# A change to a kernel

A Trainium2 kernel in raw Bass for eight cores. Each change is traced through the code before it is run; then its result is given, and at the end why.

## The inputs

From the reference program:

~~~python
D_MODEL = 2048
BATCH = 1
SEQ = 8192
DEPTH = 1
CHUNK = 64
SGU_BLOCK = 128
D_A = 2048
G_A = 8
DG_A = D_A // G_A
D_B = 2048
CONV_W = 31
D_FF = 5632
PLE_DIM = 256
IN_COLS = 2 * D_A + 2 * D_B + 2 * D_MODEL
EPS = 1e-6
def setup_inputs(seed: int = 0) -> dict:
    key = jax.random.key(seed)
    ks = iter(jax.random.split(key, 40))
    L = DEPTH
    def w(shape, fan_in):
        return jax.random.normal(next(ks), shape, jnp.float32) * fan_in ** -0.5
    def gain(shape):
        return 1.0 + 0.05 * jax.random.normal(next(ks), shape, jnp.float32)
    def bias(shape):
        return 0.02 * jax.random.normal(next(ks), shape, jnp.float32)
    return {
        "x": jax.random.normal(next(ks), (BATCH, SEQ, D_MODEL), jnp.float32),
        "p": jax.random.normal(next(ks), (DEPTH, BATCH, SEQ, PLE_DIM), jnp.float32),
        "ffn1_norm": gain((L, D_MODEL)),
        "ffn1_w_gate": w((L, D_MODEL, D_FF), D_MODEL),
        "ffn1_w_up": w((L, D_MODEL, D_FF), D_MODEL),
        "ffn1_w_down": w((L, D_FF, D_MODEL), D_FF),
        "mix_norm": gain((L, D_MODEL)),
        "w_in": w((L, D_MODEL, IN_COLS), D_MODEL),
        "sgu_ln_g": gain((L, D_A)),
        "sgu_ln_b": bias((L, D_A)),
        "sgu_w": w((L, G_A, SGU_BLOCK, SGU_BLOCK), SGU_BLOCK) * 0.5,
        "sgu_b": 1.0 + 0.05 * jax.random.normal(next(ks), (L, G_A, SGU_BLOCK), jnp.float32),
        "w_a_proj": w((L, D_A, D_MODEL), D_A),
        "dw_w": w((L, CONV_W, D_B), CONV_W),
        "dw_b": bias((L, D_B)),
        "conv_ln_g": gain((L, D_B)),
        "conv_ln_b": bias((L, D_B)),
        "w_b_proj": w((L, D_B, D_MODEL), D_B),
        "w_out": w((L, D_MODEL, D_MODEL), D_MODEL),
        "ffn2_norm": gain((L, D_MODEL)),
        "ffn2_w_gate": w((L, D_MODEL, D_FF), D_MODEL),
        "ffn2_w_up": w((L, D_MODEL, D_FF), D_MODEL),
        "ffn2_w_down": w((L, D_FF, D_MODEL), D_FF),
        "ple_norm": gain((L, D_MODEL)),
        "w_ple_gate": w((L, D_MODEL, D_MODEL), D_MODEL),
        "w_ple_proj": w((L, PLE_DIM, D_MODEL), PLE_DIM),
        "final_norm": gain((D_MODEL,)),
    }
~~~

## The kernel

This version passes the check below. Parts that the changes do not touch are left out, as marked.

~~~python
import numpy as np
from contextlib import ExitStack
import concourse.bass as bass
import concourse.mybir as mybir
from concourse.bass_utils import run_bass_kernel_spmd
F32 = mybir.dt.float32
BF16 = mybir.dt.bfloat16
ALU = mybir.AluOpType
AF = mybir.ActivationFunctionType
D = 2048
FF = 5632
T = 1024
TN = 512
HN = 32
NDC = 16
# ... lines 16 to 19 left out
NS = 6
V_F1, V_MIX, V_SG, V_SB, V_DWB, V_CG, V_CB, V_F2, V_PLE, V_FIN = range(10)
NV = 10
A, B, H = 0, 1, 2
SLICES = [(0, 16), (16, 32), (32, 44)]
DG0S = (0, 16)
class Marks:
# ... lines 27 to 32 left out
    def ev(self, sem, event, frees=()):
        n = self.count.get(sem, 0) + 1
        self.count[sem] = n
        self.value[sem, event] = n
        for buf in frees:
            self.freed[buf] = (sem, n)
        return 1
    def at(self, sem, event):
        return self.value.get((sem, event), 1)
class Slots:
    def __init__(self, name, n, marks):
        self.name, self.n, self.marks = name, n, marks
        self.where = {}
# ... lines 46 to 50 left out
    def take(self, use):
        i = self.k % self.n
        self.k += 1
        before = self.holder[i]
        self.holder[i] = use
        self.where[use] = i
        self.holder_before[use] = before
        return i, None if before is None else self.marks.freed.get((self.name, before), (None, 1))
class Walked:
    def then_inc(self, sem, n):
        return self
    def wait_ge(self, sem, n):
        return self
# ... lines 64 to 67 left out
def glu_units(i, halo):
    js = list(range(SLICES[i][0] // 2, SLICES[i][1] // 2))
    xs = (A, H, B) if halo else (A, B)
# ... lines 71 to 77 left out
def down_units(i, halo):
    xs = (A, H, B) if halo else (A, B)
    normal = 3 if i == 2 else 8
    for q in range(normal):
        for x in xs:
            yield x, q
    for q in range(normal, 8):
        for x in xs[:-1]:
            yield x, q
    for q in range(normal, 8):
        yield B, q
def wo_units():
    for lo, hi in ((0, 3), (3, 8)):
        for x in (A, B):
            for q in range(lo, hi):
                yield x, q
def ple_units():
    for lo, hi in ((0, 8), (8, 16)):
        for x in (A, B):
            for dc in range(lo, hi):
# ... lines 98 to 113 stand in the diff
    def din(name, shape):
        return nc.dram_tensor(name, shape, F32, kind="ExternalInput").ap()
    xT = din("xT", [D, T])
    xh = din("xh", [D, HN])
# ... lines 118 to 124 left out
    for nm, nt, nk in (("f1g", 22, 16), ("f1u", 22, 16), ("f1d", 16, 16), ("f1e", 8, 12), ("win", 48, 16),
                       ("wa", 8, 16), ("wb", 8, 16), ("wo", 8, 16),
                       ("f2g", 22, 16), ("f2u", 22, 16), ("f2d", 16, 16), ("f2e", 8, 12),
                       ("wpg", 8, 16)):
        wd[nm] = din(nm, [nt, 128, nk * 256])
    wpp_d = din("wpp", [128, 2 * D])
    oT = nc.dram_tensor("oT", [D, T], F32, kind="ExternalOutput").ap()
    hsp = nc.dram_tensor("hsp", [128, 2 * NDC * TN], F32, kind="Internal").ap()
# ... lines 133 to 138 left out
    def sb(name, shape, dt):
        return st.enter_context(nc.sbuf_tensor(name, shape, dt))
    def sem(name):
        return st.enter_context(nc.semaphore(name))
    h = sb("h", [128, 2, NDC, TN], F32)
    xn = sb("xn", [128, 2, NDC, TN], BF16)
    ring = sb("ring", [128, NS, 4096], BF16)
    G = sb("G", [128, 16896], BF16)
    hh = sb("hh", [128, NDC, HN], F32)
    ztail = sb("ztail", [128, NDC, HN], BF16)
    tmp = sb("tmp", [128, 4, TN], F32)
    tmd = sb("tmd", [128, TN], F32)
    tmph = sb("tmph", [128, 4, 2 * HN], F32)
    sq = sb("sq", [128, 4, TN], BF16)
    ident = sb("ident", [128, 128], BF16)
    rs = sb("rs", [128, 2, TN], F32)
    rstdh = sb("rstdh", [128, HN], F32)
# ... lines 156 to 161 stand in the diff
    Cc = sb("Cc", [128, NDC, 128], F32)
    hmask = sb("hmask_sb", [128, 1], F32)
    vstats = sb("vstats", [128, 4, 4, 6], F32)
    vmv = sb("vmv", [128, 4, 2], F32)
    vrs = sb("vrs", [128, 4], F32)
    vnm = sb("vnm", [128, 4], F32)
    ps = st.enter_context(nc.psum_tensor("ps", [128, 8, 512], F32))
# ... lines 169 to 171 left out
    R1 = h[:, A, :, :]
    vtm = h[:, A, :, :].rearrange("p (t a) n -> p t (a n)", t=4)
    hB = h[:, B, :, :].rearrange("p k n -> p (k n)").bitcast(BF16)
    vhat = hB[:, 0:8192].rearrange("p (t c) -> p t c", c=D)
    ya = hB[:, 8192:16384].rearrange("p (k n) -> p k n", n=TN)
    m = [G[:, p * 8192:(p + 1) * 8192].rearrange("p (k n) -> p k n", n=TN) for p in range(2)]
    yb = [m[1], xn[:, A, :, :]]
# ... lines 179 to 185 left out
    ev, at = marks.ev, marks.at
# ... lines 187 to 189 left out
    sqs = Slots("sq", 4, marks)
# ... lines 191 to 196 left out
    w_ld = [sem("w_ld%d" % i) for i in range(NS)]
# ... lines 198 to 200 left out
    consts_ok = sem("consts_ok")
    ident_ok = sem("ident_ok")
    wm_masked = sem("wm_masked")
# ... lines 204 to 209 stand in the diff
    xnh_ok = sem("xnh_ok")
    gate_ok = sem("gate_ok")
# ... lines 212 to 228 left out
    y_ok = sem("y_ok")
# ... lines 230 to 237 left out
    def weight_order():
        def ffn(s):
            for i, (f0, f1) in enumerate(SLICES):
                for j in range(f0 // 2, f1 // 2):
                    yield s + "g", j
                    yield s + "u", j
                for q in range(8):
                    yield (s + "d", i * 8 + q) if i < 2 else (s + "e", q)
        yield from ffn("f1")
        for p in range(2):
            for j in range(8):
                yield "win", 8 + j
            for j in range(8):
                yield "win", 24 + j
                yield "win", 16 + j
            for j in range(8):
                yield "win", j
            for j in range(8):
                yield "win", 32 + j
                yield "wa", j
            for j in range(8):
                yield "win", 40 + j
                yield "wb", j
        for j in range(8):
            yield "wo", j
        yield from ffn("f2")
        for j in range(8):
            yield "wpg", j
    order = list(weight_order())
    def nk_of(t):
# ... lines 268 to 276 stand in the diff
        def bank(use):
            b, freed = banks.take(use)
# ... lines 279 to 281 left out
        def weight(key):
            if key not in have:
                t = tile[0]
                tile[0] += 1
                e.wait_ge(w_ld[t % NS], 16 * (t // NS + 1))
                have[key] = t
            return have[key], wview(have[key])
        def mms(out, lhs, rhs, nk, first=True, ready=None):
            for k in range(nk):
                if ready is not None:
                    e.wait_ge(xn_ok, at(xn_ok, (ready[0], ready[1], k)))
# ... lines 293 to 303 stand in the diff
            i = sqs.where.get((s, H), 0)
            for dc in range(NDC):
# ... lines 306 to 314 stand in the diff
                    tu, wu = weight((s, "u", j))
                    if x == H:
# ... lines 317 to 319 left out
                        for c, (wt, fl) in enumerate(((wg, 0), (wg, 1), (wu, 0), (wu, 1))):
# ... lines 321 to 324 left out
                    for fl in range(2):
                        f = 2 * j + fl
                        for kind, t, wt in (("gate", tg, wg), ("up", tu, wu)):
                            use = (s, kind, x, f)
                            b = bank(use)
# ... lines 330 to 341 stand in the diff
                    if x == H:
                        if q == 0:
                            e.wait_ge(g_ok, at(g_ok, (s, H, f1 // 2 - 1)))
# ... lines 345 to 350 left out
                    if q == 0:
                        e.wait_ge(g_ok, at(g_ok, (s, x, f1 - 1)))
                    for l in range(2):
                        dc = 2 * q + l
                        use = (s, "down", i, x, dc)
# ... lines 356 to 367 stand in the diff
            e.wait_ge(z_ok, at(z_ok, (p, c)))
            for k0 in DG0S:
                j = dgs.where.get((p, c, k0), 0)
                e.wait_ge(dgd_ok, at(dgd_ok, (p, c, k0)))
                e.wait_ge(dga_ok, at(dga_ok, (p, c, k0)))
                for k in range(k0, min(k0 + 16, CW)):
# ... lines 374 to 389 stand in the diff
                t1, _ = weight((p, "v", 2 * cb + 1))
                s0 = t0 % NS
                wt = ring[:, s0:s0 + 2, :].rearrange("p s (k n) -> p s k n", n=256)
                for tb in range(4):
                    use = (p, "v", tb, cb)
                    b = bank(use)
# ... lines 396 to 404 stand in the diff
                ta, wta = weight((p, "glu_a", c // 2))
# ... lines 406 to 409 left out
                if halo:
                    if c == 0:
                        e.wait_ge(xnh_ok, at(xnh_ok, "mix"))
                    b = bank((p, "glu_h", c))
                    for n, wt in enumerate((wtb, wta)):
                        ins = mms(ps[:, b, n * HN:(n + 1) * HN], lambda k: wt[:, k, l * 128:(l + 1) * 128],
                                  lambda k: xnh[:, k, :], NDC, n == 0)
# ... lines 417 to 426 stand in the diff
                b = bank((p, "s", c))
                for tb in range(4):
                    if c == 0:
                        e.wait_ge(vhat_ok, at(vhat_ok, (p, tb)))
                    ins = e.matmul(ps[:, b, tb * 128:(tb + 1) * 128], vhat[:, tb, c * 128:(c + 1) * 128],
                                   wmT[:, c // 2, :], start=(tb == 0), stop=True, skip_group_check=True)
                ins.then_inc(mm_ok, ev(mm_ok, (p, "s", c)))
                b = bank((p, "u", c))
# ... lines 435 to 441 stand in the diff
                    for l in range(2):
# ... lines 443 to 452 left out
                    for l in range(2):
                        use = (p, "mixp", side, 2 * j + l)
                        b = bank(use)
# ... lines 456 to 462 stand in the diff
                    e.wait_ge(m_ok, at(m_ok, (x, 2, NDC - 1)))
                for l in range(2):
                    dc = 2 * q + l
                    use = ("wo", x, dc)
# ... lines 467 to 477 stand in the diff
                use = ("pg", x, dc)
                b = bank(use)
# ... lines 480 to 497 stand in the diff
            for gl in range(4):
# ... lines 499 to 513 stand in the diff
            if freed:
                e.wait_ge(freed[0], freed[1])
            return i
        def sq_take(use):
            i, freed = sqs.take(use)
            if freed:
# ... lines 520 to 525 stand in the diff
            i = sq_take((s, H))
# ... lines 527 to 533 stand in the diff
            e.activation(rstdh[:, :], ps[:, banks.where.get((s, "stath"), 0), 0:HN], AF.Sqrt, bias=EPS).then_inc(
                std_ok, ev(std_ok, (s, H), [("bank", (s, "stath"))]))
        def silu(s, x, f):
            use = (s, "gate", x, f)
            i = tmp_take(use)
            e.wait_ge(mm_ok, at(mm_ok, use))
            e.activation(tmp[:, i, :], ps[:, banks.where[use], :], AF.Silu).then_inc(
                gate_ok, ev(gate_ok, use, [("bank", use)]))
        def ffn(s, nxt):
            halo = s == "f1"
            for i in range(3):
                for n, (x, j) in enumerate(glu_units(i, halo)):
                    if x == H:
                        use = (s, "h", j)
                        k, freed = tmphs.take(use)
                        if freed:
                            e.wait_ge(freed[0], freed[1])
                        e.wait_ge(mm_ok, at(mm_ok, use))
                        e.activation(tmph[:, k, :], ps[:, banks.where[use], 0:2 * HN], AF.Silu).then_inc(
                            gate_ok, ev(gate_ok, use))
                        continue
                    for fl in range(2):
                        silu(s, x, 2 * j + fl)
                        if s == "f1" and i == 0 and n == 0:
                            for dc in range(8 * fl, 8 * fl + 8):
                                if dc % 4 == 0:
                                    e.wait_ge(x_ld[B][dc // 4], 16)
                                square(s, B, dc)
                        if s == "f1" and i == 0 and n == 1 and fl == 0:
                            std(s, B)
            for x, q in down_units(2, halo):
                if x == H:
                    if q == 7:
                        e.wait_ge(hh_ok, at(hh_ok, (s, 2, 7)))
                        square_h(nxt)
                else:
                    for dc in (2 * q, 2 * q + 1):
                        e.wait_ge(h_ok, at(h_ok, (s, 2, x, dc)))
                        square(nxt, x, dc)
                if q == 7 and x == (H if halo else A):
                    std(nxt, A)
                    if halo:
                        std_h(nxt)
            std(nxt, B)
        def diagonals(p, c):
            for k0 in DG0S:
# ... lines 580 to 582 left out
                for k in range(k0 + 1, min(k0 + 16, CW), 2):
                    ins = e.activation(dg[p][:, j, k - k0, :], ident[:, :], AF.Identity, scale=dww[:, c, k:k + 1])
# ... lines 585 to 592 stand in the diff
            use = (p, "glu_b", c)
            i = tmp_take(use)
            e.wait_ge(mm_ok, at(mm_ok, use))
            e.activation(tmp[:, i, :], ps[:, banks.where[use], :], AF.Sigmoid).then_inc(
# ... lines 597 to 600 left out
            if p == 0:
# ... lines 602 to 606 left out
                e.activation(tmph[:, i, 0:HN], ps[:, banks.where[use], 0:HN], AF.Sigmoid).then_inc(
                    gate_ok, ev(gate_ok, use))
                e.wait_ge(z_ok, at(z_ok, (p, c)))
                e.activation(ztail[:, c, :], zt[p][:, zi, TN:TN + HN], AF.Copy).then_inc(ztail_ok, ev(ztail_ok, c))
            else:
                e.wait_ge(ztail_ok, at(ztail_ok, c))
                e.activation(zt[p][:, zi, 0:HN], ztail[:, c, :], AF.Copy).then_inc(zh_ok, ev(zh_ok, (p, c)))
        def mix(p):
            for cb in range(4):
                for tb in range(4):
                    use = (p, "v", tb, cb)
                    if p == 0 and cb == 0:
                        e.wait_ge(h_sp[A][tb], 16)
                    if p == 1 and cb == 0:
                        e.wait_ge(m_ok, at(m_ok, (0, 2, 4 * tb + 3)))
                    e.wait_ge(mm_ok, at(mm_ok, use))
                    e.activation(vtm[:, tb, cb * 512:(cb + 1) * 512], ps[:, banks.where[use], :], AF.Copy).then_inc(
                        v_ok, ev(v_ok, use, [("bank", use)]))
            e.wait_ge(vmv_ok, at(vmv_ok, (p, 3)))
            e.activation(vrs[:, :], vmv[:, :, 1], AF.Sqrt, bias=EPS).then_inc(vsd_ok, ev(vsd_ok, p))
            for c in range(NDC):
                if c >= 1:
                    diagonals(p, c - 1)
                if c >= 2:
                    conv_squares(p, c - 2)
                glu(p, c)
                if c < 4:
                    if c == 0:
                        e.wait_ge(vnm_ok, at(vnm_ok, p))
                    if p == 0 and c % 2 == 0:
                        e.wait_ge(h_sp[B][c // 2], 16)
                    e.activation(vhat[:, c, :], vtm[:, c, :], AF.Identity, bias=vnm[:, c:c + 1],
                                 scale=vrs[:, c:c + 1]).then_inc(vhat_ok, ev(vhat_ok, (p, c)))
# ... lines 640 to 646 stand in the diff
            for c in range(NDC):
                e.wait_ge(yn_ok, at(yn_ok, (p, c)))
                e.activation(yb[p][:, c, :], R1[:, c, :], AF.Silu, bias=vecs[:, V_CB, c:c + 1],
                             scale=vecs[:, V_CG, c:c + 1]).then_inc(yb_ok, ev(yb_ok, (p, c)))
            e.wait_ge(ya_ok, at(ya_ok, (p, NDC - 1)))
            for side in (0, 1):
                for dm in range(NDC):
                    use = (p, "mixg", side, dm)
                    i = tmp_take(use)
                    e.wait_ge(mm_ok, at(mm_ok, use))
                    e.activation(tmp[:, i, :], ps[:, banks.where[use], :], AF.Sigmoid).then_inc(
                        gate_ok, ev(gate_ok, use, [("bank", use)]))
        def wo():
            for x, q in wo_units():
                for dc in (2 * q, 2 * q + 1):
                    e.wait_ge(h_ok, at(h_ok, ("wo", x, dc)))
                    square("f2", x, dc)
                if (x, q) == (A, 7):
                    std("f2", A)
            std("f2", B)
        def ple():
            units = list(ple_units())
            for n, (x, dc) in enumerate(units):
                use = ("pg", x, dc)
                i = tmp_take(use)
                e.wait_ge(mm_ok, at(mm_ok, use))
                e.activation(tmp[:, i, :], ps[:, banks.where[use], :], AF.Sigmoid).then_inc(
                    gate_ok, ev(gate_ok, use, [("bank", use)]))
                if n:
                    xx, dd = units[n - 1]
                    e.wait_ge(h_ok, at(h_ok, ("ple", xx, dd)))
                    square("fin", xx, dd)
                if (x, dc) == (B, 10):
                    std("fin", A)
            e.wait_ge(h_ok, at(h_ok, ("ple", B, NDC - 1)))
            square("fin", B, NDC - 1)
            std("fin", B)
        for dc in range(NDC):
            if dc % 4 == 0:
                e.wait_ge(x_ld[A][dc // 4], 16)
            square("f1", A, dc)
        e.wait_ge(cst, 80)
        square_h("f1")
        std("f1", A)
        std_h("f1")
        ffn("f1", "mix")
        mix(0)
        mix(1)
        wo()
        ffn("f2", "ple")
        ple()
    def dve_prog(e):
        def recip(s, x):
            e.wait_ge(std_ok, at(std_ok, (s, x)))
            e.reciprocal(rs[:, x, :], rs[:, x, :]).then_inc(rstd_ok, ev(rstd_ok, (s, x)))
# ... lines 702 to 714 left out
        def product(s, x, f):
            gate, up = (s, "gate", x, f), (s, "up", x, f)
            e.wait_ge(gate_ok, at(gate_ok, gate))
            e.wait_ge(mm_ok, at(mm_ok, up))
            e.tensor_tensor(gbuf[:, f % 16, x, :], tmp[:, tmps.where[gate], :], ps[:, banks.where[up], :],
                            ALU.mult).then_inc(g_ok, ev(g_ok, (s, x, f), [("bank", up), ("tmp", gate)]))
        def ffn(s, vi, nxt, vn):
            halo = s == "f1"
            for i in range(3):
# ... lines 724 to 752 left out
                for x, q in down_units(i, halo):
                    if x == H:
                        use = (s, "dh", i, q)
                        e.wait_ge(mm_ok, at(mm_ok, use))
                        e.scalar_tensor_tensor(hh[:, 2 * q:2 * q + 2, :],
                                               ps[:, banks.where[use], 0:2 * HN].rearrange("p (k n) -> p k n", n=HN),
                                               0.5, hh[:, 2 * q:2 * q + 2, :], ALU.mult, ALU.add).then_inc(
                            hh_ok, ev(hh_ok, (s, i, q), [("bank", use)]))
                        continue
                    for dc in (2 * q, 2 * q + 1):
                        use = (s, "down", i, x, dc)
                        e.wait_ge(mm_ok, at(mm_ok, use))
                        e.scalar_tensor_tensor(h[:, x, dc, :], ps[:, banks.where[use], :], 0.5, h[:, x, dc, :],
                                               ALU.mult, ALU.add).then_inc(
# ... lines 767 to 786 left out
        def conv_out(p, c):
# ... lines 788 to 791 left out
            e.tensor_scalar(R1[:, c, :], ps[:, banks.where[use], :], vecs[:, V_DWB, c:c + 1], None,
                            ALU.add).then_inc(y_ok, ev(y_ok, (p, c), [("bank", use)]))
        def glu(p, c):
# ... lines 795 to 797 left out
            if p == 0:
# ... lines 799 to 802 left out
                e.scalar_tensor_tensor(zt[p][:, zi, 0:HN], ps[:, banks.where[use], HN:2 * HN], hmask[:, 0:1],
                                       tmph[:, tmphs.where[use], 0:HN], ALU.mult, ALU.mult).then_inc(
# ... lines 805 to 812 left out
        def mix(p):
            n = 0
            for cb in range(4):
                for tb in range(4):
                    e.wait_ge(v_ok, at(v_ok, (p, "v", tb, cb)))
                    e.bn_stats(vstats[:, tb, cb, :], vtm[:, tb, cb * 512:(cb + 1) * 512]).then_inc(
                        vstat_ok, ev(vstat_ok, (p, tb, cb)))
                    if p == 0:
                        if n == 0:
                            recip("mix", B)
                        elif n <= 8:
                            xns("mix", V_MIX, B, 2 * n - 2, 2 * n)
                    n += 1
            for tb in range(4):
                e.wait_ge(vstat_ok, at(vstat_ok, (p, tb, 3)))
                e.bn_aggr(vmv[:, tb, :], vstats[:, tb, :, :].rearrange("p a b -> p (a b)")).then_inc(
                    vmv_ok, ev(vmv_ok, (p, tb)))
# ... lines 830 to 844 left out
            for c in range(NDC):
# ... lines 846 to 851 left out
                e.scalar_tensor_tensor(tmp[:, i, :].rearrange("p (t i) -> p t i", i=128),
                                       ps[:, banks.where[use], :].rearrange("p (t i) -> p t i", i=128),
                                       vecs[:, V_SG, c:c + 1], Cc[:, c:c + 1, :].to_broadcast([128, 4, 128]),
                                       ALU.mult, ALU.add).then_inc(s_ok, ev(s_ok, (p, c), [("bank", use)]))
                for l in range(ln, ln + count):
                    e.tensor_tensor(R1[:, l, :], R1[:, l, :], rs[:, 1, :], ALU.subtract).then_inc(
# ... lines 858 to 864 left out
                e.tensor_tensor(ya[:, c, :], tmp[:, i, :], ps[:, banks.where[use], :], ALU.mult).then_inc(
                    ya_ok, ev(ya_ok, (p, c), [("bank", use)]))
                for l in range(ln, ln + count):
# ... lines 868 to 870 left out
                    e.tensor_tensor(R1[:, l, :], R1[:, l, :], rs[:, 0, :], ALU.mult).then_inc(
                        yn_ok, ev(yn_ok, (p, l)))
                ln += count
                if c == 0:
# ... lines 875 to 881 stand in the diff
                if c == 1:
                    e.wait_ge(std_ok, at(std_ok, (p, "conv")))
                    e.reciprocal(rs[:, 0, :], rs[:, 0, :]).then_inc(rstd_ok, ev(rstd_ok, (p, "conv")))
            for side in (0, 1):
                for dm in range(NDC):
                    gate, use = (p, "mixg", side, dm), (p, "mixp", side, dm)
                    e.wait_ge(gate_ok, at(gate_ok, gate))
                    e.wait_ge(mm_ok, at(mm_ok, use))
                    i = tmps.where[gate]
                    if side == 0:
                        e.tensor_tensor(R1[:, dm, :], tmp[:, i, :], ps[:, banks.where[use], :], ALU.mult).then_inc(
                            m_ok, ev(m_ok, (p, 0, dm), [("bank", use), ("tmp", gate)]))
                    else:
                        e.tensor_tensor(tmp[:, i, :], tmp[:, i, :], ps[:, banks.where[use], :], ALU.mult).then_inc(
                            m_ok, ev(m_ok, (p, 1, dm), [("bank", use)]))
                        e.wait_ge(m_ok, at(m_ok, (p, 1, dm)))
                        e.tensor_tensor(m[p][:, dm, :], tmp[:, i, :], R1[:, dm, :], ALU.add).then_inc(
                            m_ok, ev(m_ok, (p, 2, dm), [("tmp", gate)]))
        def wo():
            for x, q in wo_units():
                for dc in (2 * q, 2 * q + 1):
                    use = ("wo", x, dc)
                    if dc % 4 == 0:
                        e.wait_ge(h_ld[x][dc // 4], 16)
                    e.wait_ge(mm_ok, at(mm_ok, use))
                    e.tensor_tensor(h[:, x, dc, :], h[:, x, dc, :], ps[:, banks.where[use], :], ALU.add).then_inc(
                        h_ok, ev(h_ok, ("wo", x, dc), [("bank", use)]))
                    if x == B and dc >= 6:
                        norm_a("f2", V_F2, dc - 6)
        def final(x, lo, hi):
            e.wait_ge(rstd_ok, at(rstd_ok, ("fin", x)))
            for dc in range(lo, hi):
# ... lines 914 to 916 left out
                e.scalar_tensor_tensor(outs[:, n % 8, :], h[:, x, dc, :], vecs[:, V_FIN, dc:dc + 1], rs[:, x, :],
                                       ALU.mult, ALU.mult).then_inc(o_ok, ev(o_ok, (x, dc)))
        def ple():
            recip("ple", B)
            for n, (x, dc) in enumerate(ple_units()):
                gate, use = ("pg", x, dc), ("pp", x, dc)
                i = tmps.where[gate]
                e.wait_ge(gate_ok, at(gate_ok, gate))
                e.wait_ge(mm_ok, at(mm_ok, use))
                e.tensor_tensor(tmp[:, i, :], tmp[:, i, :], ps[:, banks.where[use], :], ALU.mult).then_inc(
                    pg_ok, ev(pg_ok, (x, dc), [("bank", use)]))
                e.wait_ge(pg_ok, at(pg_ok, (x, dc)))
                e.tensor_tensor(h[:, x, dc, :], h[:, x, dc, :], tmp[:, i, :], ALU.add).then_inc(
                    h_ok, ev(h_ok, ("ple", x, dc), [("tmp", gate)]))
                if n < 6:
                    xns("ple", V_PLE, B, 3 * n, min(3 * n + 3, NDC))
                if n == 26:
                    recip("fin", A)
                if n >= 27:
                    final(A, 0 if n == 27 else 3 * (n - 27) + 1, 3 * (n - 27) + 4)
            recip("fin", B)
            final(B, 0, NDC)
# ... lines 939 to 944 stand in the diff
        for half in range(2):
            use = ("cc", half)
            e.wait_ge(mm_ok, at(mm_ok, use))
            for gl in range(4):
                g = half * 4 + gl
                for c in (2 * g, 2 * g + 1):
                    e.scalar_tensor_tensor(Cc[:, c, :], ps[:, banks.where[use], gl * 128:(gl + 1) * 128],
                                           vecs[:, V_SB, c:c + 1], bsB[:, g, :], ALU.mult, ALU.add).then_inc(
# ... lines 953 to 955 left out
        for q in range(4):
            e.wait_ge(x_ld[A][q], 16)
        recip("f1", A)
        xns("f1", V_F1, A, 0, NDC)
        xn_h("f1", V_F1)
        for q in range(4):
            e.wait_ge(x_ld[B][q], 16)
        ffn("f1", V_F1, "mix", V_MIX)
        mix(0)
        mix(1)
        wo()
        ffn("f2", V_F2, "ple", V_PLE)
        ple()
    def pool_prog(e):
# ... lines 970 to 978 stand in the diff
            if t == f2_start:
                e.wait_ge(s_ok, at(s_ok, (1, NDC - 1)))
                e.dma_start(out=pTb[:, :, :], in_=pTv).then_inc(p_ld, 16)
            if t >= NS:
                done = marks.freed.get(("w", t - NS), (mm_ok, 1))
                e.wait_ge(done[0], done[1])
# ... lines 985 to 990 stand in the diff
        e.dma_start(out=vecs[:, :, :], in_=vecs_d.rearrange("p (v k) -> p v k", k=NDC)).then_inc(cst, 16)
        e.dma_start(out=dww[:, :, :], in_=dww_d.rearrange("p (c k) -> p c k", k=CW)).then_inc(cst, 16)
# ... lines 993 to 997 left out
        for x, q in ((A, 0), (B, 0), (A, 1), (A, 2), (A, 3), (B, 1), (B, 2), (B, 3)):
            e.wait_ge(h_ok, at(h_ok, ("f1", 2, x, 4 * q + 3)))
# ... lines 1000 to 1004 left out
        for q in range(4):
            e.wait_ge(h_sp[A][q], 16)
            e.wait_ge(m_ok, at(m_ok, (1, 2, 4 * q + 3)))
            e.dma_start(out=h[:, A, 4 * q:4 * q + 4, :], in_=hspv[:, A, 4 * q:4 * q + 4, :]).then_inc(h_ld[A][q], 16)
        for x in (A, B):
# ... lines 1010 to 1016 left out
    rings = (banks, tmps, tmphs, sqs, zts, dgs)
# ... lines 1018 to 1089 left out
~~~

## The check

Each version is built for the chip and then run in the instruction-level simulator with its race detector on. The run must end, and the outputs must be finite and agree with the reference within bounds. A version can fail by a data race, a semaphore race, a deadlock, NaN or inf, wrong values, a read of memory that it has not written, or a refusal by the build. The simulator fills memory that was never written with NaN and refuses most reads of bytes that still belong to an earlier tile.

## Change 1, to the kernel above

~~~diff
--- before.py
+++ after.py
@@ -98,16 +98,6 @@
                 yield x, dc
 def chunks_of(units):
     return [(x, 2 * q + l) for x, q in units if x != H for l in range(2)]
-def stat_lag(groups, lag):
-    after = {g: [] for g in groups}
-    rest = []
-    for n, (x, dc) in enumerate(groups):
-        m = n + lag + x
-        if m < len(groups):
-            after[groups[m]].append((x, dc))
-        else:
-            rest.append((x, dc))
-    return after, rest
 XN_A = {2: (0, 3), 3: (3, 6), 4: (6, 9), 5: (9, 12), 6: (12, 14), 7: (14, 16)}
 def build_nc():
     nc = bass.Bass("TRN2", target_bir_lowering=False, dynamic_dma_scratch_size=8192)
@@ -156,6 +146,7 @@
     xnh = sb("xnh", [128, NDC, HN], BF16)
     ones1 = sb("ones1", [128, 128], BF16)
     onesD = sb("onesD", [128, 128], BF16)
+    onesF = sb("onesF", [128, 128], F32)
     vecs = sb("vecs_sb", [128, NV, NDC], F32)
     dww = sb("dww_sb", [128, NDC, CW], F32)
     wmT = sb("wmT", [128, 8, 128], BF16)
@@ -204,6 +195,7 @@
     cc_ok = sem("cc_ok")
     mm_ok = sem("mm_ok")
     sq_ok = sem("sq_ok")
+    sum_ok = sem("sum_ok")
     std_ok = sem("std_ok")
     rstd_ok = sem("rstd_ok")
     xn_ok = sem("xn_ok")
@@ -268,9 +260,6 @@
         return 12 if order[t][0] in ("f1e", "f2e") else 16
     def wview(t):
         return ring[:, t % NS, 0:nk_of(t) * 256].rearrange("p (k n) -> p k n", n=256)
-    f_last = {"f1": stat_lag(chunks_of(down_units(2, True)), 1), "f2": stat_lag(chunks_of(down_units(2, False)), 1)}
-    wo_lag = stat_lag(chunks_of(wo_units()), 1)
-    ple_lag = stat_lag(list(ple_units()), 2)
     def pe_prog(e):
         tile = [0]
         have = {}
@@ -293,11 +282,10 @@
                 ins = e.matmul(out, lhs(k), rhs(k), start=(first and k == 0), stop=(k == nk - 1),
                                skip_group_check=True)
             return ins
-        def stat(s, x, dc):
-            e.wait_ge(sq_ok, at(sq_ok, (s, x, dc)))
-            i = sqs.where.get((s, x, dc), 0)
-            e.matmul(ps[:, 6 + x, :], onesD[:, :], sq[:, i, :], start=(dc == 0), stop=(dc == NDC - 1),
-                     skip_group_check=True).then_inc(mm_ok, ev(mm_ok, (s, "stat", x, dc), [("sq", (s, x, dc))]))
+        def stat(s, x):
+            e.wait_ge(sum_ok, at(sum_ok, (s, x, NDC - 1)))
+            e.matmul(ps[:, 6 + x, :], onesF[:, :], rs[:, x, :], start=True, stop=True,
+                     skip_group_check=True).then_inc(mm_ok, ev(mm_ok, (s, "stat", x)))
         def stat_h(s):
             b = bank((s, "stath"))
             e.wait_ge(sq_ok, at(sq_ok, (s, H)))
@@ -306,9 +294,8 @@
                 ins = e.matmul(ps[:, b, 0:HN], onesD[:, :], sq[:, i, dc * HN:(dc + 1) * HN], start=(dc == 0),
                                stop=(dc == NDC - 1), skip_group_check=True)
             ins.then_inc(mm_ok, ev(mm_ok, (s, "stath"), [("sq", (s, H))]))
-        def ffn(s, nxt, rest):
+        def ffn(s, nxt):
             halo = s == "f1"
-            after, left = f_last[s]
             for i, (f0, f1) in enumerate(SLICES):
                 for n, (x, j) in enumerate(glu_units(i, halo)):
                     tg, wg = weight((s, "g", j))
@@ -330,12 +317,8 @@
                             mms(ps[:, b, :], lambda k: wt[:, k, fl * 128:(fl + 1) * 128], lambda k: xn[:, x, k, :],
                                 NDC, True, (s, x) if f == 0 and kind == "gate" else None).then_inc(
                                 mm_ok, ev(mm_ok, use, [("w", t)]))
-                            if i == 0 and x == A and f == 0 and kind == "gate":
-                                for xx, dc in rest:
-                                    stat(s, xx, dc)
-                            if s == "f1" and i == 0 and x == A and f == 2 and kind == "gate":
-                                for dc in range(NDC):
-                                    stat(s, B, dc)
+                            if i == 0 and x == A and kind == "gate" and f == (2 if s == "f1" else 0):
+                                stat(s, B)
                 for x, q in down_units(i, halo):
                     t, wt = weight((s, "d", i, q))
                     nk = f1 - f0
@@ -356,12 +339,10 @@
                         b = bank(use)
                         mms(ps[:, b, :], lambda k: wt[:, k, l * 128:(l + 1) * 128], lambda k: gbuf[:, k, x, :],
                             nk).then_inc(mm_ok, ev(mm_ok, use, [("w", t)]))
-                        if i == 2:
-                            for xx, dd in after[x, dc]:
-                                stat(nxt, xx, dd)
-                            if halo and (x, dc) == (B, 6):
+                        if i == 2 and (x, dc) == (B, 6):
+                            stat(nxt, A)
+                            if halo:
                                 stat_h(nxt)
-            return left
         def conv(p, c):
             zi = zts.where.get((p, c), 0)
             b = bank((p, "conv", c))
@@ -374,16 +355,14 @@
                     ins = e.matmul(ps[:, b, :], dg[p][:, j, k - k0, :], zt[p][:, zi, 2 + k:2 + k + TN],
                                    start=(k == 0), stop=(k == CW - 1), skip_group_check=True)
                 ins.then_inc(mm_ok, ev(mm_ok, (p, "conv", c, k0), [("dg", (p, c, k0)), ("zt", (p, c))]))
-        def conv_stats(p, c):
-            e.wait_ge(sq_ok, at(sq_ok, (p, "y", c)))
-            e.matmul(ps[:, 6, :], onesD[:, :], sq[:, sqs.where.get((p, "y", c), 0), :], start=(c == 0),
-                     stop=(c == NDC - 1),
-                     skip_group_check=True).then_inc(mm_ok, ev(mm_ok, (p, "csum", c), [("sq", (p, "y", c))]))
-            e.wait_ge(sq_ok, at(sq_ok, (p, "ysq", c)))
-            e.matmul(ps[:, 7, :], onesD[:, :], sq[:, sqs.where.get((p, "ysq", c), 0), :], start=(c == 0),
-                     stop=(c == NDC - 1),
-                     skip_group_check=True).then_inc(mm_ok, ev(mm_ok, (p, "csq", c), [("sq", (p, "ysq", c))]))
-        def mix(p, rest):
+        def conv_stats(p):
+            e.wait_ge(sum_ok, at(sum_ok, (p, "y", NDC - 1)))
+            e.matmul(ps[:, 6, :], onesF[:, :], rs[:, 1, :], start=True, stop=True,
+                     skip_group_check=True).then_inc(mm_ok, ev(mm_ok, (p, "csum")))
+            e.wait_ge(sum_ok, at(sum_ok, (p, "ysq", NDC - 1)))
+            e.matmul(ps[:, 7, :], onesF[:, :], rs[:, 0, :], start=True, stop=True,
+                     skip_group_check=True).then_inc(mm_ok, ev(mm_ok, (p, "csq")))
+        def mix(p):
             halo = p == 0
             for cb in range(4):
                 t0, _ = weight((p, "v", 2 * cb))
@@ -396,9 +375,8 @@
                     mms(ps[:, b, :].rearrange("p (s n) -> p s n", s=2), lambda k: xn[:, p, k, tb * 128:(tb + 1) * 128],
                         lambda k: wt[:, :, k, :], NDC, True, ("mix", p) if cb == 0 and tb == 0 else None).then_inc(
                         mm_ok, ev(mm_ok, use, [("w", t0), ("w", t1)]))
-                    if cb == 0 and tb == 0:
-                        for xx, dc in rest:
-                            stat("mix", xx, dc)
+                    if p == 0 and cb == 0 and tb == 0:
+                        stat("mix", B)
             for c in range(NDC):
                 l = c % 2
                 tb_, wtb = weight((p, "glu_b", c // 2))
@@ -417,10 +395,7 @@
                     ins.then_inc(mm_ok, ev(mm_ok, (p, "glu_h", c), [("w", ta), ("w", tb_)]))
                 if c >= 1:
                     conv(p, c - 1)
-                if c >= 2:
-                    conv_stats(p, c - 2)
             conv(p, NDC - 1)
-            conv_stats(p, NDC - 2)
             for c in range(NDC):
                 l = c % 2
                 t, wt = weight((p, "u", c // 2))
@@ -435,7 +410,7 @@
                 mms(ps[:, b, :], lambda k: wt[:, k, l * 128:(l + 1) * 128], lambda k: xn[:, p, k, :],
                     NDC).then_inc(mm_ok, ev(mm_ok, (p, "u", c), [("w", t)]))
                 if c == 0:
-                    conv_stats(p, NDC - 1)
+                    conv_stats(p)
             for side in (0, 1):
                 for j in range(8):
                     tg, wg = weight((p, "mixg", side, j))
@@ -456,7 +431,6 @@
                         mms(ps[:, b, :], lambda k: wp[:, k, l * 128:(l + 1) * 128], lambda k: src[:, k, :],
                             NDC).then_inc(mm_ok, ev(mm_ok, use, [("w", tp)]))
         def wo():
-            after, left = wo_lag
             for x, q in wo_units():
                 t, wt = weight(("wo", q))
                 if q == 0:
@@ -467,11 +441,9 @@
                     b = bank(use)
                     mms(ps[:, b, :], lambda k: wt[:, k, l * 128:(l + 1) * 128], lambda k: m[x][:, k, :],
                         NDC).then_inc(mm_ok, ev(mm_ok, use, [("w", t)]))
-                    for xx, dd in after[x, dc]:
-                        stat("f2", xx, dd)
-            return left
-        def ple(rest):
-            after, left = ple_lag
+                    if (x, dc) == (B, 6):
+                        stat("f2", A)
+        def ple():
             for n, (x, dc) in enumerate(ple_units()):
                 t, wt = weight(("wpg", dc // 2))
                 l = dc % 2
@@ -480,18 +452,16 @@
                 mms(ps[:, b, :], lambda k: wt[:, k, l * 128:(l + 1) * 128], lambda k: xn[:, x, k, :],
                     NDC, True, ("ple", x) if dc == 0 else None).then_inc(mm_ok, ev(mm_ok, use, [("w", t)]))
                 if n == 0:
-                    for xx, dd in rest:
-                        stat("ple", xx, dd)
+                    stat("ple", B)
                     e.wait_ge(p_ld, 32)
                 use = ("pp", x, dc)
                 b = bank(use)
                 mms(ps[:, b, :], lambda k: wpp[:, k, dc * 128:(dc + 1) * 128],
                     lambda k: pTb[:, k, x * TN:(x + 1) * TN], 2).then_inc(mm_ok, ev(mm_ok, use))
-                for xx, dd in after[x, dc]:
-                    stat("fin", xx, dd)
-            for xx, dd in left:
-                stat("fin", xx, dd)
-        e.wait_ge(consts_ok, 3)
+                if (x, dc) == (B, 9):
+                    stat("fin", A)
+            stat("fin", B)
+        e.wait_ge(consts_ok, 4)
         e.wait_ge(wm_masked, 1)
         for half in range(2):
             b = bank(("cc", half))
@@ -499,15 +469,14 @@
                 ins = e.matmul(ps[:, b, gl * 128:(gl + 1) * 128], ones1[:, :], wmT[:, half * 4 + gl, :],
                                start=(gl == 0), stop=True, skip_group_check=True)
             ins.then_inc(mm_ok, ev(mm_ok, ("cc", half)))
-        for dc in range(NDC):
-            stat("f1", A, dc)
+        stat("f1", A)
         stat_h("f1")
-        left = ffn("f1", "mix", [])
-        mix(0, left)
-        mix(1, [])
-        left = wo()
-        left = ffn("f2", "ple", left)
-        ple(left)
+        ffn("f1", "mix")
+        mix(0)
+        mix(1)
+        wo()
+        ffn("f2", "ple")
+        ple()
     def act_prog(e):
         def tmp_take(use):
             i, freed = tmps.take(use)
@@ -520,6 +489,9 @@
                 e.wait_ge(freed[0], freed[1])
             return i
         def square(s, x, dc):
+            if dc == 0:
+                e.activation(rs[:, x, :], h[:, x, dc, :], AF.Square).then_inc(sq_ok, ev(sq_ok, (s, x, dc)))
+                return
             i = sq_take((s, x, dc))
             e.activation(sq[:, i, :], h[:, x, dc, :], AF.Square).then_inc(sq_ok, ev(sq_ok, (s, x, dc)))
         def square_h(s):
@@ -527,7 +499,7 @@
             e.activation(sq[:, i, :].rearrange("p (k n) -> p k n", n=HN), hh[:, :, :], AF.Square).then_inc(
                 sq_ok, ev(sq_ok, (s, H)))
         def std(s, x):
-            e.wait_ge(mm_ok, at(mm_ok, (s, "stat", x, NDC - 1)))
+            e.wait_ge(mm_ok, at(mm_ok, (s, "stat", x)))
             e.activation(rs[:, x, :], ps[:, 6 + x, :], AF.Sqrt, bias=EPS).then_inc(std_ok, ev(std_ok, (s, x)))
         def std_h(s):
             e.wait_ge(mm_ok, at(mm_ok, (s, "stath")))
@@ -585,8 +557,9 @@
                 ins.then_inc(dga_ok, ev(dga_ok, (p, c, k0)))
         def conv_squares(p, c):
             e.wait_ge(y_ok, at(y_ok, (p, c)))
-            i = sq_take((p, "y", c))
-            e.activation(sq[:, i, :], R1[:, c, :], AF.Copy).then_inc(sq_ok, ev(sq_ok, (p, "y", c)))
+            if c == 0:
+                e.activation(rs[:, 0, :], R1[:, c, :], AF.Square).then_inc(sq_ok, ev(sq_ok, (p, "ysq", c)))
+                return
             i = sq_take((p, "ysq", c))
             e.activation(sq[:, i, :], R1[:, c, :], AF.Square).then_inc(sq_ok, ev(sq_ok, (p, "ysq", c)))
         def glu(p, c):
@@ -640,7 +613,7 @@
             diagonals(p, NDC - 1)
             conv_squares(p, NDC - 2)
             conv_squares(p, NDC - 1)
-            e.wait_ge(mm_ok, at(mm_ok, (p, "csum", NDC - 1)))
+            e.wait_ge(mm_ok, at(mm_ok, (p, "csum")))
             e.activation(rs[:, 1, :], ps[:, 6, :], AF.Copy).then_inc(mu_ok, ev(mu_ok, p))
             e.wait_ge(var_ok, at(var_ok, (p, "var")))
             e.activation(rs[:, 0, :], tmd[:, :], AF.Sqrt, bias=EPS).then_inc(std_ok, ev(std_ok, (p, "conv")))
@@ -875,7 +848,7 @@
                     e.wait_ge(mu_ok, at(mu_ok, p))
                     e.tensor_tensor(tmd[:, :], rs[:, 1, :], rs[:, 1, :], ALU.mult).then_inc(
                         var_ok, ev(var_ok, (p, "musq")))
-                    e.wait_ge(mm_ok, at(mm_ok, (p, "csq", NDC - 1)))
+                    e.wait_ge(mm_ok, at(mm_ok, (p, "csq")))
                     e.wait_ge(var_ok, at(var_ok, (p, "musq")))
                     e.tensor_tensor(tmd[:, :], ps[:, 7, :], tmd[:, :], ALU.subtract).then_inc(
                         var_ok, ev(var_ok, (p, "var")))
@@ -939,6 +912,7 @@
         e.memset(ones1[:, :], 1.0).then_inc(consts_ok, 1)
         e.memset(onesD[:, :], 1.0 / D).then_inc(consts_ok, 1)
         e.memset(ident[:, :], 1.0).then_inc(consts_ok, 1)
+        e.memset(onesF[:, :], 1.0 / D).then_inc(consts_ok, 1)
         e.wait_ge(wm_ld, 16)
         e.memset(wmT[64:128, :, 0:64], 0.0).then_inc(wm_masked, 1)
         e.wait_ge(cst, 80)
@@ -970,9 +944,73 @@
         e.dma_start(out=wmT[:, :, :], in_=wsT_d.rearrange("p (g i) -> p g i", i=128)).then_inc(wm_ld, 16)
         f2_start = order.index(("f2g", 0))
         f2_last = order.index(("f2g", SLICES[2][0] // 2)) + NS
+        def sums(s, x, lo, hi):
+            for dc in range(lo, hi):
+                if dc:
+                    e.wait_ge(sq_ok, at(sq_ok, (s, x, dc)))
+                    if dc == 1:
+                        e.wait_ge(sq_ok, at(sq_ok, (s, x, 0)))
+                    else:
+                        e.wait_ge(sum_ok, at(sum_ok, (s, x, dc - 1)))
+                    e.tensor_tensor(rs[:, x, :], rs[:, x, :], sq[:, sqs.where.get((s, x, dc), 0), :],
+                                    ALU.add).then_inc(sum_ok, ev(sum_ok, (s, x, dc), [("sq", (s, x, dc))]))
+        def conv_sums(p, c):
+            if c == 0:
+                e.wait_ge(y_ok, at(y_ok, (p, 0)))
+                return
+            if c == 1:
+                e.wait_ge(y_ok, at(y_ok, (p, 1)))
+                e.tensor_tensor(rs[:, 1, :], R1[:, 0, :], R1[:, 1, :], ALU.add).then_inc(sum_ok, ev(sum_ok, (p, "y", 1)))
+                e.wait_ge(sq_ok, at(sq_ok, (p, "ysq", 0)))
+            else:
+                e.wait_ge(y_ok, at(y_ok, (p, c)))
+                e.wait_ge(sum_ok, at(sum_ok, (p, "ysq", c - 1)))
+                e.tensor_tensor(rs[:, 1, :], rs[:, 1, :], R1[:, c, :], ALU.add).then_inc(
+                    sum_ok, ev(sum_ok, (p, "y", c)))
+            e.wait_ge(sq_ok, at(sq_ok, (p, "ysq", c)))
+            e.tensor_tensor(rs[:, 0, :], rs[:, 0, :], sq[:, sqs.where.get((p, "ysq", c), 0), :], ALU.add).then_inc(
+                sum_ok, ev(sum_ok, (p, "ysq", c), [("sq", (p, "ysq", c))]))
+        last = {"f1": order.index(("f1e", 0)) + NS, "wo": order.index(("wo", 0)) + NS, "f2": order.index(("f2e", 0)) + NS,
+                "ple": order.index(("wpg", 0)) + NS}
+        glu0 = [i + NS for i, k in enumerate(order) if k == ("win", 24)]
         for t, (name, j) in enumerate(order):
+            for s, nxt in (("f1", "mix"), ("f2", "ple")):
+                q = t - last[s]
+                if 0 <= q < 3:
+                    sums(nxt, A, 2 * q, 2 * q + 2)
+                    sums(nxt, B, max(2 * q - 2, 0), 2 * q)
+                if q == 3:
+                    sums(nxt, A, 6, NDC)
+                    sums(nxt, B, 4, 6)
+                if 4 <= q <= 8:
+                    sums(nxt, B, 2 * q - 2, NDC if q == 8 else 2 * q)
+            q = t - last["wo"]
+            if q == 0:
+                sums("f2", A, 0, 6)
+            if 1 <= q < 3:
+                sums("f2", B, 2 * q - 2, 2 * q)
+            if q == 3:
+                sums("f2", B, 4, 6)
+                sums("f2", A, 6, NDC)
+            if 4 <= q <= 8:
+                sums("f2", B, 2 * q - 2, NDC if q == 8 else 2 * q)
+            for p in range(2):
+                q = t - glu0[p]
+                if q >= 0 and q % 2 == 0 and q < 16:
+                    for c in (q - 3, q - 2):
+                        if c >= 0:
+                            conv_sums(p, c)
+                if q == 16:
+                    for c in (13, 14, 15):
+                        conv_sums(p, c)
+            if t == 6:
+                sums("f1", B, 0, NDC)
+            if t == last["ple"]:
+                sums("fin", A, 0, 8)
+            if t == last["ple"] + 1:
+                sums("fin", B, 0, 2)
             if t == 2:
-                e.wait_ge(consts_ok, 3)
+                e.wait_ge(consts_ok, 4)
                 e.affine_select(ident[:, :], ident[:, :], [[-1, 128]], ALU.is_equal, 0.0, base=0,
                                 channel_multiplier=1).then_inc(ident_ok, 1)
                 e.wait_ge(x_ld[A][3], 16)
@@ -985,6 +1023,11 @@
             if t == f2_last:
                 e.dma_start(out=wpp, in_=wpp_d.rearrange("p (k n) -> p k n", k=2)).then_inc(p_ld, 16)
             e.dma_start(out=ring[:, t % NS, 0:nk_of(t) * 256], in_=wd[name][j]).then_inc(w_ld[t % NS], 16)
+            if t == 1:
+                sums("f1", A, 0, NDC)
+        sums("fin", B, 2, 8)
+        sums("fin", A, 8, NDC)
+        sums("fin", B, 8, NDC)
     def sp_prog(e):
         for q in range(4):
             e.dma_start(out=h[:, A, 4 * q:4 * q + 4, :], in_=xTv[:, 4 * q:4 * q + 4, 0:TN]).then_inc(x_ld[A][q], 16)
~~~

### Trace

1. The diff in order.
 - `stat_lag`, `f_last`, `wo_lag` and `ple_lag` are removed.
 - `onesF` [128,128] F32 and semaphore `sum_ok` are added.
 - PE `stat` becomes one fp32 matmul of `onesF` and `rs[:, x, :]` into bank 6 + x. `conv_stats` does the same from `rs` 1 and 0 into banks 6 and 7.
 - The call sites of `stat` and `conv_stats` move.
 - ACT `square` and `conv_squares` write chunk 0 straight into `rs`. Later chunks go to the 4 slots of `sq`. The y copy is dropped.
 - DVE adds a memset of `onesF`. The `consts_ok` waits of PE and Pool go from 3 to 4.
 - Pool gains `sums` and `conv_sums`, placed between weight DMAs.

2. Space and operands. `onesF` adds 512 bytes per partition.
 - The large printed tensors are h 65536, xn 32768, ring 49152 and G 33792: 181248.
 - hh 2048, ztail 1024, tmp 8192, tmd 2048, tmph 1024, sq 4096, ident 256, rs 4096 and rstdh 128 bring 204160.
 - xnh 1024, ones1 and onesD 512, vecs 640, dww 1984 (31 taps), wmT 2048 and Cc 8192 bring 218560.
 - hmask, vstats, vmv, vrs and vnm are 452: 219012, and `onesF` makes 219524.
 - With 224 KiB less the 8192 of scratch the limit is about 221,000, so about 1,500 bytes remain against the printed allocations.
 - Pool's `tensor_tensor` reads and writes SBUF only, and the PE matmul has two fp32 SBUF operands and a PSUM output of 512 fp32, one bank. Nothing here is refused.

3. Constants. Four DVE memsets each add 1 to `consts_ok`, and PE and Pool wait for 4. Does `onesF` get its bytes before `stat("f1", A)`? `e.wait_ge(consts_ok, 4)` precedes it on PE, which closes the question.

4. The first use, f1 A. ACT puts chunk 0 in `rs[:, 0, :]` and chunks 1 to 15 in `sq`. Pool, after the DMA of t = 1, runs `sums("f1", A, 0, NDC)`.
 - At dc = 1 it waits for `sq_ok` of chunks 1 and 0, later for `sum_ok` of dc − 1, so the in-place addition is ordered.
 - Each sum frees the slot through `("sq", (s, x, dc))` on `sum_ok`. ACT and Pool both go 1 to 15, so four slots suffice.
 - PE then waits for `(s, x, NDC - 1)` and multiplies. ACT's `std` overwrites `rs` only after `mm_ok` of that matmul.

5. f1 B. Pool runs it at t = 6, before the wait for tile 0. Tiles 0 to 5 are issued by then. ACT squares B in the first A unit, and PE's `stat(s, B)` comes after gate f = 2. Could ACT need a bank or tile that Pool withholds? Before that stat PE needs only tiles 0 to 2 and five banks for f = 0 to 2; the number of banks is in a left-out line, but banks 6 and 7 are held apart. No cycle appears from the printed lines.

6. `rs` reused. Does `square("mix", A, 0)` overwrite an rstd that DVE still needs? It follows `e.wait_ge(h_ok, at(h_ok, (s, 2, x, dc)))`, raised by DVE on the last down slice, which consumes matmuls made from the f1-normalised xn. The old reads lie behind it. Likewise `conv_squares(p, 0)` follows `y_ok`, which DVE raises after its last reads of the old `rs[:, 0, :]`.

7. The end of f1, ACT's side. `for x, q in down_units(2, halo)` with normal = 3 yields A, H, B for q = 0, 1, 2; then A, H for q = 3 to 7; then B for q = 3 to 7. ACT's squares therefore run A0 A1, B0 B1, A2 A3, B2 B3, A4 A5, B4 B5, A6 A7 and so on to A15. Chunk 0 takes no slot. Numbering the slot takes from here: A1 = 0, B1 = 1, A2 = 2, A3 = 3, B2 = 4, B3 = 5, A4 = 6, A5 = 7, B4 = 8, B5 = 9, A6 = 10, A7 = 11, A8 = 12.

8. The end of f1, Pool's side. With q = t − last["f1"]:
 - q = 0 sums A0, A1.
 - q = 1 sums A2, A3, then B0, B1.
 - q = 2 sums A4, A5, then B2, B3.
 - q = 3 runs `sums(nxt, A, 6, NDC)` and only then `sums(nxt, B, 4, 6)`.

 Is the changed order harmless at q = 1? Pool wants A3 (take 3) while B1 (take 1) is unsummed. Takes 0 to 3 fit in four slots, and A2's and A3's sums need nothing further. At q = 2 Pool wants A5 (take 7), which reuses the slot of take 3, A3, already summed. A4 (take 6) reuses A2's; B2 and B3 (takes 4, 5) reuse A1's and B1's, both summed by the end of q = 1. This closes too.

9. q = 3. Pool sums A6 and A7: takes 8 to 11 are B4, B5, A6, A7, replacing B2, B3, A4, A5, all summed. A6 and A7 complete. Pool then waits for `sq_ok` of (mix, A, 8).
 - ACT reaches `sq_take` for A8, take 12. Its slot is `self.k % self.n` with `sqs = Slots("sq", 4, marks)`, so the holder before it is take 8, B4, whatever the starting offset.
 - B4 is freed by `ev(sum_ok, (s, x, dc), [("sq", (s, x, dc))])` of (mix, B, 4), which Pool issues only after A15.
 - ACT waits for a `sum_ok` count above that of A15, while Pool waits for `sq_ok` of A8. Neither moves.

10. Could another increment satisfy either wait? `sum_ok` is incremented by Pool alone and `sq_ok` by ACT alone, each in program order. `square_h("mix")` lies after A15 on ACT, so its take does not shift takes 8 to 12. No schedule avoids the cycle. Everything behind it stops: PE holds at `stat("mix", A)` after (B, 6), and Pool issues no more weights.

11. The wo phase, for comparison. ACT's order is A0–5, B0–5, A6–15, B6–15. Pool at q = 3 runs `sums("f2", B, 4, 6)` first and then `sums("f2", A, 6, NDC)`, which matches. The ple order, A0–7, B0–7, A8–15, B8–15, matches too. The f2 tail shares the loop of step 8 and would stop in the same way, had f1 been passed.

12. Convolution sums. ACT takes one slot per c from 1, and Pool consumes c in the same order. The wait on `sum_ok` of (ysq, c − 1) covers (y, c − 1) as well, since the count includes it. DVE's in-place subtraction on `R1` follows `mu_ok`, which follows `csum` and all y sums. No fault is found.

13. Weighing. The accesses to `rs`, `onesF` and banks 6 and 7 examined here are ordered. The cycle of step 9 is certain, arises at the end of the first FFN, and comes before any output. The forecast is a deadlock between ACT and Pool over the `sq` slots.

Verdict before the run: it deadlocks (chance of passing: 3 in 100).

### Result

The version deadlocked.

~~~text
DeadlockException: Deadlock detected!
simulate(): machine quiescent with 5 timeline(s) still parked — deadlock:
  Core 0: PL waits for ACT, ACT waits for PL.
  Core 0: PL is stuck at I-24789 (EventSemaphore, just before kernel.py:955): sq_ok (Sem146) is 47 and must be >= 48. ACT I-19555 (Activation, kernel.py:496) would add 1, but comes 1 instruction after I-19554, where ACT is stuck; 146 more instructions would add to it.
  Core 0: ACT is stuck at I-19554 (EventSemaphore, just before kernel.py:496): sum_ok (Sem147) is 40 and must be >= 49. PL I-24791 (TensorTensor, kernel.py:955) would add 1, but comes 2 instructions after I-24789, where PL is stuck; 169 more instructions would add to it.
  Core 0: DVE is stuck at I-22123 (EventSemaphore, just before kernel.py:738): mm_ok (Sem145) is 314 and must be >= 317. PE I-6722 (Matmult, kernel.py:287) would add 1, but comes 1 instruction after I-6721, where PE is stuck; 757 more instructions would add to it.
  Core 0: SP is stuck at I-25721 (EventSemaphore, just before kernel.py:1043): h_ok (Sem154) is 87 and must be >= 88. DVE I-22124 (TensorScalarPtr, kernel.py:738) would add 1, but comes 1 instruction after I-22123, where DVE is stuck; 168 more instructions would add to it.
  Core 0: PE is stuck at I-6721 (EventSemaphore, just before kernel.py:287): sum_ok (Sem147) is 40 and must be >= 48. PL I-24791 (TensorTensor, kernel.py:955) would add 1, but comes 2 instructions after I-24789, where PL is stuck; 169 more instructions would add to it.
~~~

## Trying a fix

Step 9 found this cycle. Pool's `sq_ok` wait (47, needs 48) is for (mix, A, 8). ACT's `sum_ok` wait (40, needs 49) is for B4, behind A8 to A15. At q == 3, Pool must sum B4 and B5 first.

~~~diff
--- before.py
+++ after.py
@@ -981,6 +981,6 @@
                     sums(nxt, B, max(2 * q - 2, 0), 2 * q)
                 if q == 3:
+                    sums(nxt, B, 4, 6)
                     sums(nxt, A, 6, NDC)
-                    sums(nxt, B, 4, 6)
                 if 4 <= q <= 8:
                     sums(nxt, B, 2 * q - 2, NDC if q == 8 else 2 * q)
~~~

B4 and B5 are squared before A6, so both slots come free before A8 and A9 need them. The shared loop mends the f2 tail too. The total counts and space stay as they were. The remaining risk is a fault in the convolution, wo or ple phases, which have not yet run; their printed orders of squares and sums agree and their weight tiles are issued in time, so a pass is likely. Chance of passing: 88 in 100.

The patched version passed the check.

The run confirms that the exchange at `q == 3` alone cures the fault; the patched version was not run on a chip. It adds no wait and gives up no part of the change: Pool takes B4 and B5 in the order in which ACT squares them. The same lines serve the f2 tail, so both tails are mended, and the printed lines show no further place to mend.

## Why change 1 failed

The deciding rule is in the code: `sq_take` reuses a slot only after its holder is freed, so the freeing engine must not, before it has freed that slot, wait for a chunk that needs it. Before the change PE freed the slots in ACT's order, since `stat_lag` was built from the same `down_units`. A chip would hang too: the two waits are in the program, and the Trainium skill's hang guide names unsatisfiable semaphore waits.

The trace in hindsight. The forecast of a deadlock was right, and step 9 decided it; steps 7, 8 and 10, on which it rests, hold. One detail of step 5 is false: PE needs tiles 0 to 3 before `stat(s, B)`, not 0 to 2, because `tu, wu = weight((s, "u", j))` for j = 1 waits for tile 3 ahead of gate f = 2. Tiles 0 to 5 are issued by then, so the step's conclusion stands.

Step 5 leaned on a bank count and unit order in left-out lines, and step 12 on the left-out line that sets `count`, which puts DVE's subtraction behind the printed wait for `mu_ok`. The patched version, which keeps those lines, settles both for the simulator. It also confirms that the space in step 2 suffices, and that the order of A before B at q = 1 and q = 2 is harmless, as step 8 argued. Step 11's claim that the f2 tail would stop likewise was not reached by the failing run; the patched version, which changes that shared loop, passes there.

To carry over. When a consumer is moved to another engine and drains a small ring of slots, list producer and consumer order chunk by chunk: the consumer must not wait for a chunk whose slot is held by one it takes later, nor for a chunk that the producer writes after such a one. Other differences of order close no cycle over the slots, and those at q = 1 and q = 2 are harmless.
